# A change to a kernel

A Trainium2 kernel in Tile for eight cores. Each change is traced through the code before it is run; then its result is given, and at the end why.

## The inputs

From the reference program:

~~~python
D_MODEL = 1024
BATCH = 1
SEQ = 1024
DEPTH = 1
CHUNK = 64
Q_BLOCK = 128
HEAD_DIM = D_MODEL // 16
N_HEADS_DIFF = D_MODEL // 256
N_HEADS_SB = D_MODEL // 128
DIFF_QK_WIDTH = N_HEADS_DIFF * 2 * HEAD_DIM
DIFF_V_WIDTH = N_HEADS_DIFF * 2 * HEAD_DIM
SB_WIDTH = N_HEADS_SB * HEAD_DIM
N_BRANCHES = 2
IN_WIDTH = 2 * DIFF_QK_WIDTH + DIFF_V_WIDTH + 3 * SB_WIDTH + N_BRANCHES * D_MODEL
D_FF = ((8 * D_MODEL // 3 + 255) // 256) * 256
CONV_WIDTH = 3
N_BUCKETS = 32
MAX_DISTANCE = 128
NORM_EPS = 1e-6
kernel_name = "hybrid_diff_stickbreak_convffn_block"
_drawn_inputs = setup_float32
def setup_float32(seed: int = 0) -> dict:
    key = jax.random.key(0)
    ks = jax.random.split(key, 20)
    f32 = jnp.float32
    nrm = lambda k, shape, s: jax.random.normal(k, shape, f32) * s
    return {
        "x": nrm(ks[0], (BATCH, SEQ, D_MODEL), 1.0),
        "norm_mix_g": 1.0 + nrm(ks[1], (DEPTH, D_MODEL), 0.02),
        "w_in": nrm(ks[2], (DEPTH, D_MODEL, IN_WIDTH), D_MODEL ** -0.5),
        "diff_lambda_q1": nrm(ks[3], (DEPTH, HEAD_DIM), 0.1),
        "diff_lambda_k1": nrm(ks[4], (DEPTH, HEAD_DIM), 0.1),
        "diff_lambda_q2": nrm(ks[5], (DEPTH, HEAD_DIM), 0.1),
        "diff_lambda_k2": nrm(ks[6], (DEPTH, HEAD_DIM), 0.1),
        "diff_subln_g": 1.0 + nrm(ks[7], (DEPTH, 2 * HEAD_DIM), 0.02),
        "rel_bias": nrm(ks[8], (N_BUCKETS, N_HEADS_DIFF), 0.5),
        "w_branch_diff": nrm(ks[9], (DEPTH, DIFF_V_WIDTH, D_MODEL), DIFF_V_WIDTH ** -0.5),
        "w_branch_sb": nrm(ks[10], (DEPTH, SB_WIDTH, D_MODEL), SB_WIDTH ** -0.5),
        "w_out": nrm(ks[11], (DEPTH, D_MODEL, D_MODEL), D_MODEL ** -0.5),
        "norm_ffn_g": 1.0 + nrm(ks[12], (DEPTH, D_MODEL), 0.02),
        "w_ffn_up": nrm(ks[13], (DEPTH, D_MODEL, 2 * D_FF), D_MODEL ** -0.5),
        "ffn_conv_w": nrm(ks[14], (DEPTH, CONV_WIDTH, D_FF), CONV_WIDTH ** -0.5),
        "ffn_conv_b": nrm(ks[15], (DEPTH, D_FF), 0.02),
        "w_ffn_down": nrm(ks[16], (DEPTH, D_FF, D_MODEL), D_FF ** -0.5),
        "norm_final_g": 1.0 + nrm(ks[17], (D_MODEL,), 0.02),
    }
def setup_float32(seed=0):
    import zlib
    import numpy as np
    out = dict(_drawn_inputs(seed))
    spreads = {}
    factors = {'norm_mix_g': 2.876,
     'diff_lambda_q1': 4.769,
     'diff_lambda_k1': 3.463,
     'diff_lambda_q2': 8.0,
     'diff_subln_g': 6.245,
     'norm_ffn_g': 4.03,
     'ffn_conv_b': 5.586,
     'norm_final_g': 2.871}
    for name, (base, spread) in spreads.items():
        noise = np.random.default_rng([zlib.crc32(name.encode()), seed]).standard_normal(out[name].shape)
        drawn = base * np.exp(spread * noise) if base else spread * noise
        out[name] = __import__('jax').numpy.asarray(drawn.astype(out[name].dtype))
    for name, factor in factors.items():
        out[name] = (out[name] * factor).astype(out[name].dtype)
    return out
def setup_inputs():
    return {k: jnp.asarray(v).astype(jnp.bfloat16) for k, v in setup_float32(0).items()}
~~~

## The kernel

This version passes the check below. Parts that the changes do not touch are left out, as marked.

~~~python
import contextlib
import math
import numpy as np
import concourse.bass as bass
from concourse import mybir
from concourse.replica_groups import get_cc_xor_peer_info
BF = mybir.dt.bfloat16
F32 = mybir.dt.float32
ACT = mybir.ActivationFunctionType
ALU = mybir.AluOpType
AX = mybir.AxisListType
ET = mybir.EngineType
D = 1024
S = 1024
FF = 2816
FH = FF // 2
NT = FH // 128
EPS = 1e-6
NEG = -30000.0
GROUP = [list(range(8))]
def input_shard_spec():
    return {
        "x": (None, ("core_a", "core_b", "hbm"), None),
        "rel_bias": (None, ("core_a", "core_b")),
        "w_ffn_down": (None, "hbm", None),
    }
def _bucket(rel):
    n = abs(rel)
    v = n if n < 8 else min(8 + int(math.floor(2.0 * math.log2(n / 8.0) + 1e-9)), 15)
    return v + (16 if rel > 0 else 0)
def carve(region, off, shape, dt=BF):
    n = (2 if dt == F32 else 1) * int(np.prod(shape))
    v = region[:, off : off + n]
    if dt == F32:
        v = v.bitcast(F32)
    if len(shape) > 1:
        names = "abc"[: len(shape)]
        v = v.rearrange("p (%s) -> p %s" % (" ".join(names), " ".join(names)), **{k: d for k, d in zip(names, shape)})
    return v
def kernel(tc, ins, outs):
    nc = tc.nc
    pid = nc.partition_id()
    par = pid % 2
# ... lines 44 to 53 left out
    with contextlib.ExitStack() as es:
# ... lines 55 to 58 left out
        small = es.enter_context(tc.sbuf_pool(name="small", bufs=4))
        dram = es.enter_context(tc.tile_pool(name="dram", bufs=1, space=bass.MemoryType.DRAM))
        ps1 = es.enter_context(tc.psum_pool(name="ps1", bufs=1))
        def psA(shape=(128, 512), dt=F32):
            return ps1.tile(list(shape), dt, name="psA", tag="A", bufs=3)
        def psG(shape=(128, 512), dt=F32):
            return ps1.tile(list(shape), dt, name="psG", tag="G", bufs=1)
        def psS(shape=(128, 1024), dt=F32):
            return ps1.tile(list(shape), dt, name="psS", tag="S", bufs=2)
        RA = act.tile([128, 8192], BF, name="RA")
        RB = act.tile([128, 8192], BF, name="RB")
        wgm = wts.tile([128, 16384], BF, name="wgm")
        wbx = wts.tile([128, 16384], BF, name="wbx")
        wq = wts.tile([128, 8, 128], BF, name="wq")
        wk = wts.tile([128, 8, 128], BF, name="wk")
        wv = wts.tile([128, 8, 128], BF, name="wv")
        wa = wts.tile([128, 8, FH], BF, name="wa")
        wb = wts.tile([128, 8, FH], BF, name="wb")
# ... lines 77 to 82 left out
        xo = act.tile([128, D], BF, name="xo")
        rrow = act.tile([2, 8, 128], BF, name="rrow")
        qT = act.tile([128, S], BF, name="qT")
        kd = act.tile([128, S], BF, name="kd")
        ks = act.tile([128, S], BF, name="ks")
        V = act.tile([128, 3, 8, 64], BF, name="V")
        dV = act.tile([128, 8, 64], BF, name="dV")
        sp0 = act.tile([128, 2048], BF, name="sp0")
        tg = act.tile([128, 2048], BF, name="tg")
        RC = act.tile([128, 4096], BF, name="RC")
        asum = [carve(RC, 2048, [4, 512]), carve(RA, 0, [8, 512])]
        sp = [carve(sp0, 0, [4, 512]), carve(RA, 4096, [8, 512])]
        E = [carve(RC, 0, [4, 512]), carve(RB, 2048, [8, 512])]
        snd = act.tile([128, 8, 128], BF, name="snd")
        rcv = act.tile([128, 8, 128], BF, name="rcv")
        snds = act.tile([128, 8, 64], BF, name="snds")
        rcvs = act.tile([128, 8, 64], BF, name="rcvs")
        hown = act.tile([128, 8, 128], BF, name="hown")
        h2own = act.tile([128, 8, 132], BF, name="h2own")
        h2par = act.tile([128, 8, 132], BF, name="h2par")
        lst = act.tile([128, 8, 2], BF, name="lst")
        hx = act.tile([128, 8, 3, 2], BF, name="hx")
        hrem = act.tile([128, 8, 2], BF, name="hrem")
# ... lines 106 to 108 left out
        rpar = carve(wvf, 512, [128], F32)
        rrem = carve(wvf, 768, [2], F32)
# ... lines 111 to 114 left out
        dpsy = carve(RC, 1024, [2, 512])
        dprx = [carve(wq[:].rearrange("p a b -> p (a b)"), 512 * h, [512]) for h in range(2)]
        dpry = [carve(wk[:].rearrange("p a b -> p (a b)"), 512 * h, [512]) for h in range(2)]
        x1 = carve(RA, 4096, [D], F32)
        junk = act.tile([128, D], BF, name="junk")
        rb = carve(RA, 4096, [S], F32)
        manual = contextlib.ExitStack()
        manual.enter_context(tc.manual_schedule(engines={ET.PE, ET.Activation, ET.DVE, ET.Pool, ET.SP}))
        def wcols(off, n):
            return w_in[:, bass.ds(off, n)].rearrange("(k p) c -> p k c", p=128)
        gmr = const.tile([8, 128], BF, name="gmr")
        nc.scalar.dma_start(gmr[:], ins["norm_mix_g"][0].rearrange("(t f) -> t f", f=128))
        relb = const.tile([32, 1], BF, name="relb")
# ... lines 128 to 130 left out
        pre = const.tile([8, 1], BF, name="pre")
        nc.scalar.activation(pre[:], gmr[:, 0:1], ACT.Softplus)
        oh = const.tile([32, 384], BF, name="oh")
        bdr = dram.tile([1, 384], BF, name="bdr")
        bvec = const.tile([1, 384], BF, name="bvec")
        brev = const.tile([128, 256], BF, name="brev")
        brsrc = bass.AP(tensor=bdr[:].tensor, offset=bdr[:].offset, ap=[[1, 128], [1, 256]])
        nc.sync.dma_start(xo[:], x[:, :])
        nc.sync.dma_start(wq[:, :, 0:64], wcols(pid * 64, 64))
        nc.sync.dma_start(wq[:, :, 64:128], wcols(pid * 64 + 1536, 64))
        nc.sync.dma_start(wk[:, :, 0:64], wcols(pid * 64 + 512, 64))
        nc.sync.dma_start(wk[:, :, 64:128], wcols(pid * 64 + 2048, 64))
        coll = contextlib.ExitStack()
        cc = coll.enter_context(
            tc.collective(
                replica_groups=GROUP, alternate_barrier_sems=True, shared_outs=[hT, rrow[:], V[:, 1, :, :], rcvs[:], rcv[:]], sems=9
            )
        )
        srow, sv, sas, sad = cc.sems[5:9]
        ones = const.tile([128, 128], BF, name="ones")
        nc.vector.memset(ones[:], 1.0)
        ident = const.tile([128, 128], BF, name="ident")
        jrev = const.tile([128, 128], BF, name="jrev")
        tri = const.tile([128, 128], BF, name="tri")
        shf = const.tile([128, 128], BF, name="shf")
        shl = const.tile([128, 128], BF, name="shl")
# ... lines 157 to 166 left out
        mhalf = const.tile([128, 4], F32, name="mhalf")
        nc.vector.memset(mhalf[:], -0.5)
        epsc = const.tile([128, 1], F32, name="epsc")
        nc.vector.memset(epsc[:], EPS)
        vecs = const.tile([128, 128], BF, name="vecs")
        nc.gpsimd.memset(vecs[:], 0.0)
        warm = psG()
        for _ in range(14):
            nc.tensor.matmul(warm[:, 0:128], ones[:], ones[:], start=True, stop=True)
        gt = psA((128, 8), BF)
        nc.tensor.transpose(gt[:], gmr[:], ident[0:8, 0:8])
        gmc = const.tile([128, 8], F32, name="gmc")
        nc.vector.tensor_copy(gmc[:], gt[:])
        def rstd_from(ssq, scale, bias, width=1):
            s = small.tile([128, width], F32, name="std")
            nc.scalar.activation(s[:], ssq, ACT.Sqrt, bias=bias, scale=scale)
            r = small.tile([128, width], F32, name="rs_b")
            nc.vector.reciprocal(r[:], s[:])
            return r
        def table(func):
            nc.scalar.activation(pre[:], epsc[0:8, :], func)
        rs = const.tile([128, 8], F32, name="rs")
        pvs = {}
        def v_mm(j):
            pvs[j] = psS((128, 2, 64))
            for k in range(8):
                nc.tensor.matmul(pvs[j][:], hT[:, j, k, :], wv[:, k, :], start=k == 0, stop=k == 7)
        def v_out(j):
            nc.scalar.activation(V[:, 0:3:2, j, :], pvs.pop(j)[:], ACT.Identity, scale=rs[:, j : j + 1])
        def dv_half(h):
            j0 = 4 * h
            pd = psA((128, 4, 64))
            nc.tensor.matmul(pd[:], shf[:], V[:, 2, j0 : j0 + 4, :], start=True, stop=False)
            if j0 == 0:
                nc.tensor.matmul(pd[:, 1:4, :], shl[:], V[:, 2, 0:3, :], start=False, stop=True)
            else:
                nc.tensor.matmul(pd[:], shl[:], V[:, 2, j0 - 1 : j0 + 3, :], start=False, stop=True)
            nc.vector.tensor_copy(dV[:, j0 : j0 + 4, :], pd[:])
        def sb_z(h, i):
            nb = 4 * (h + 1)
            q0 = max(i * 128 - 512 * h, 0)
            pz = psA()
            nc.tensor.matmul(
                pz[:, q0:512], ks[:, i * 128 : (i + 1) * 128], qT[:, 512 * h + q0 : 512 * (h + 1)], start=True, stop=True
# ... lines 211 to 226 left out
        def sb_e(h, i):
            nb = 4 * (h + 1)
            q0 = max(i * 128 - 512 * h, 0)
            a0 = max((i + 1) * 128 - 512 * h, 0)
            pc = psA()
            nc.tensor.matmul(pc[:, q0:512], tri[:], sp[h][:, i, q0:512], start=True, stop=i == nb - 1)
            if i < nb - 1:
                nc.tensor.matmul(pc[:, a0:512], ones[:], asum[h][:, i, a0:512], start=False, stop=True)
            nc.scalar.activation(E[h][:, i, q0:512], pc[:, q0:512], ACT.Exp, scale=-1.0)
            if i >= 4 * h:
                blk = E[h][:, i, q0 : q0 + 128]
# ... lines 238 to 240 left out
        def sb_pv(j):
            h, c = j // 4, (j % 4) * 128
            po = psA((128, 64))
            for i in range(j, -1, -1):
                nc.tensor.matmul(po[:], E[h][:, i, c : c + 128], dV[:, i, :], start=i == j, stop=i == 0)
            nc.vector.tensor_tensor(snds[:, j, :], po[:], V[:, 2, j, :], ALU.add)
        def diff_s(j):
# ... lines 248 to 250 left out
            for c0 in range(0, n, 512):
# ... lines 252 to 256 left out
                if lo < hi:
                    off = 256 - (n - lo)
                    nc.tensor.matmul(
                        s[:, lo:hi], jrev[:], brev[:, off : off + hi - lo], start=False, stop=True, skip_group_check=True
                    )
            nm = small.tile([128, 1], F32, name="nm")
            nc.vector.tensor_reduce(nm[:], s[:, 0:n], AX.X, ALU.max, negate=True)
            return s, nm
        def diff_exp(j, s, nm):
            n = (j + 1) * 128
            p = work.tile([128, S], BF, name="p")
            rsum = small.tile([128, 1], F32, name="rsum")
            nc.scalar.activation(p[:, 0:n], s[:, 0:n], ACT.Exp, bias=nm[:], accum_out=rsum[:])
            return p, rsum
        def diff_t(j, p, rsum):
            pt = psA((128, 8, 128), BF)
            for i in range(j + 1):
                nc.tensor.transpose(pt[:, i, :], p[:, i * 128 : (i + 1) * 128], ident[:])
            pT = work.tile([128, 8, 128], BF, name="pT")
            nc.vector.tensor_copy(pT[:, 0 : j + 1, :], pt[:, 0 : j + 1, :])
            ri = small.tile([128, 1], F32, name="ri")
            nc.vector.reciprocal(ri[:], rsum[:])
            return pT, ri
        def diff_pv(j, pT, ri):
            po = psA((128, 128))
            for i in range(j + 1):
                nc.tensor.matmul(po[:], pT[:, i, :], V[:, 0:2, i, :], start=i == 0, stop=i == j)
            nc.vector.tensor_scalar(snd[:, j, :], po[:], ri[:], None, ALU.mult)
        class Gate:
            def __init__(self, c, ps=psG):
                self.c, self.ps, self.k = c, ps, 0
            def step(self, n=8):
                c = self.c
                if self.k == 0:
                    self.pg = self.ps()
                for k in range(self.k, min(self.k + n, 8)):
                    nc.tensor.matmul(self.pg[:], hown[:, k, :], wg[:, k, c * 512 : (c + 1) * 512], start=k == 0, stop=k == 7)
                self.k = min(self.k + n, 8)
            def act(self):
                assert self.k == 8
                nc.scalar.activation(tg[:, self.c * 512 : (self.c + 1) * 512], self.pg[:], ACT.Tanh, scale=rhalf[:])
        nc.gpsimd.tensor_copy(oh[:], ohf)
        pts = [psS((128, 4, 128), BF), psS((128, 4, 128), BF)]
        for k in range(8):
            nc.tensor.transpose(pts[k // 4][:, k % 4, :], xo[:, k * 128 : (k + 1) * 128], ident[:])
        def keep_warm(n):
            for _ in range(n):
                nc.tensor.matmul(warm[:], ident[:], xo[:, 0:512], start=True, stop=True)
        keep_warm(3)
        ssq = small.tile([128, 1], F32, name="ssq")
        nc.scalar.activation(junk[:], xo[:], ACT.Square, accum_out=ssq[:])
        ro = const.tile([128, 1], F32, name="ro")
        incs = []
        pieces = ((0, 1), (1, 2), (2, 4), (4, 6), (6, 8))
        for n, (k0, k1) in enumerate(pieces):
# ... lines 312 to 321 left out
            if n == 3:
                rhl = const.tile([128, 2], BF, name="rhl")
                nc.vector.tensor_copy(rhl[:, 0:1], ro[:])
                nc.vector.tensor_tensor(rhl[:, 1:2], ro[:], rhl[:, 0:1], ALU.subtract)
                prt = psA((2, 128), BF)
                nc.tensor.transpose(prt[:], rhl[:], ident[:])
                rtwo = const.tile([2, 128], BF, name="rtwo")
# ... lines 329 to 332 left out
            incs.append(
                cc.remote_dma_broadcast_einops(
                    hT[:, :, ks2, :].rearrange("p r k t -> p r (k t)"),
                    hown[:, ks2, :].rearrange("p k t -> p (k t)"),
                    remote_sem=cc.sems[n],
                    repeat="R p f -> S p R f",
                )
            )
        rhalf = const.tile([128, 1], F32, name="rhalf")
        nc.vector.tensor_scalar(rhalf[:], ro[:], 0.5, None, ALU.mult)
        bps = psA((1, 384))
        nc.tensor.matmul(bps[:], relb[:], oh[:], start=True, stop=True)
        nc.scalar.copy(bvec[:], bps[:])
        keep_warm(5)
        nc.vector.tensor_tensor(shf[:], shf[:], ident[:], ALU.subtract)
        nc.vector.memset(kd[64:128, :], 0.0)
        nc.vector.memset(ks[0:64, :], 0.0)
        def load_wg(c):
            nc.sync.dma_start(
                wg[:, :, c * 256 : (c + 1) * 256],
                w_in[:, 3072 + c * 256 : 3072 + (c + 1) * 256].rearrange("(k p) c -> p k c", p=128),
            )
        nc.sync.dma_start(bdr[:], bvec[:])
        nc.sync.dma_start(wv[:, :, 0:64], wcols(pid * 64 + 1024, 64))
        nc.sync.dma_start(wv[:, :, 64:128], wcols(pid * 64 + 2560, 64))
        nc.sync.dma_start(brev[:], brsrc)
        for c in range(8):
            load_wg(c)
        cw = ins["ffn_conv_w"][0]
        for j in range(3):
            nc.sync.dma_start(
                vecs[j * NT : (j + 1) * NT, :],
                cw[j, bass.ds(par * FH, FH)].rearrange("(t f) -> t f", f=128),
            )
        nc.sync.dma_start(
            vecs[33:44, :], ins["ffn_conv_b"][0, bass.ds(par * FH, FH)].rearrange("(t f) -> t f", f=128)
        )
        nc.sync.dma_start(vecs[52:60, :], ins["norm_ffn_g"][0].rearrange("(t f) -> t f", f=128))
        nc.sync.dma_start(vecs[60:61, :], ins["diff_subln_g"][:, :])
        lamv = const.tile([128, 4, 64], BF, name="lamv")
        for n, nm in enumerate(("diff_lambda_q1", "diff_lambda_k1", "diff_lambda_q2", "diff_lambda_k2")):
            nc.sync.dma_start(lamv[:, n, :], ins[nm][0:1, :].broadcast_to([128, 64]))
        def load_up(t0, t1):
            n = (t1 - t0) * 128
            for w, base in ((wa, 0), (wb, FF)):
                nc.sync.dma_start(
                    w[:, :, t0 * 128 : t1 * 128],
                    wup[:, bass.ds(par * FH + (base + t0 * 128), n)].rearrange("(k p) c -> p k c", p=128),
                )
        pqk = [psA(), psA(), psA(), psG()]
        def row_scale():
            cc.wait_inc(srow, incr, acquire=[rrow[:]])
            prb = psS()
            for h in range(2):
# ... lines 387 to 390 left out
            for j in range(8):
                nc.tensor.matmul(prc[:, j : j + 1], rrow[:, j, :], ones[0:2, 0:1], start=True, stop=True)
            nc.scalar.copy(rb[:, 0:512], prb[:, 0:512])
            nc.scalar.copy(rs[:], prc[:])
            nc.scalar.copy(rb[:, 512:1024], prb[:, 512:1024])
        for n, (k0, k1) in enumerate(pieces):
            cc.wait_inc(cc.sems[n], incs[n], acquire=[hT[:, :, k0:k1, :]])
            for g in range(4):
                for k in range(k0, k1):
# ... lines 400 to 404 left out
        def q_out(h):
            cs = slice(h * 512, (h + 1) * 512)
            nc.vector.scalar_tensor_tensor(qT[:, cs], pqk[2 * h][:], 0.125, rb[:, cs], ALU.mult, ALU.mult)
        def ks_out(h):
            cs = slice(h * 512, (h + 1) * 512)
            nc.vector.tensor_tensor(ks[64:128, cs], pqk[2 * h + 1][64:128, :], rb[64:128, cs], ALU.mult)
        def kd_out(h):
            cs = slice(h * 512, (h + 1) * 512)
            nc.vector.tensor_tensor(kd[0:64, cs], pqk[2 * h + 1][0:64, :], rb[0:64, cs], ALU.mult)
# ... lines 414 to 426 left out
        for j in range(6):
# ... lines 428 to 431 left out
            if j > 0:
                g0.step(2 if j > 2 else 1)
        for arm in tc.SwitchCoreId([ET.Pool], n=128):
            p = get_cc_xor_peer_info(arm.logical, 1)
# ... lines 436 to 441 left out
        for w, nm in ((wbs, "w_branch_sb"), (wbd, "w_branch_diff")):
            for k in range(0, 4, 2):
                nc.sync.dma_start(
                    w[:, k : k + 2, :], ins[nm][0, k * 128 : (k + 2) * 128, :].rearrange("(k p) c -> p k c", p=128)
                )
        for k in range(0, 8, 2):
            nc.sync.dma_start(
                wo[:, k : k + 2, :], ins["w_out"][0, k * 128 : (k + 2) * 128, :].rearrange("(k p) c -> p k c", p=128)
            )
        nc.gpsimd.memset(hrem[:], 0.0)
        nc.gpsimd.memset(rrem, 0.0)
        nc.gpsimd.memset(onesf, 1.0)
        nc.gpsimd.memset(h2own[:], 0.0)
# ... lines 455 to 457 left out
        def S_(j):
            sts[j] = diff_s(j)
        def X_(j):
            sts[j] = diff_exp(j, *sts[j])
        def T_(j):
            sts[j] = diff_t(j, *sts[j])
        def P_(j):
            diff_pv(j, *sts.pop(j))
# ... lines 466 to 477 left out
        sb_e(1, 3)
        cc.wait_inc(sv, 16, acquire=[V[:, 1, :, :]])
        T_(7)
        S_(5)
# ... lines 482 to 527 left out
        nc.vector.memset(wa[:, 0, 0:1], 0.0)
        vt = psA((128, 128), BF)
        nc.tensor.transpose(vt[:], vecs[:], ident[:])
        cols = const.tile([128, 64], F32, name="cols")
        nc.vector.tensor_copy(cols[:], vt[:, 0:64])
        nc.vector.tensor_scalar(cols[:, 60:61], cols[:, 60:61], 0.8, None, ALU.mult)
        cwcol = lambda j, t: cols[:, j * NT + t : j * NT + t + 1]
        cbcol = lambda t: cols[:, 33 + t : 34 + t]
        lp = const.tile([128, 2, 64], F32, name="lp")
        nc.vector.tensor_tensor(lp[:, 0, :], lamv[:, 0, :], lamv[:, 1, :], ALU.mult)
        nc.vector.tensor_tensor(lp[:, 1, :], lamv[:, 2, :], lamv[:, 3, :], ALU.mult)
        ls = const.tile([128, 2], F32, name="ls")
        nc.vector.tensor_reduce(ls[:], lp[:], AX.X, ALU.add)
        le = const.tile([128, 2], F32, name="le")
        nc.scalar.activation(le[:], ls[:], ACT.Exp)
        nlam = const.tile([128, 1], F32, name="nlam")
        nc.vector.tensor_tensor(nlam[:], le[:, 1:2], le[:, 0:1], ALU.subtract)
        nc.vector.tensor_scalar(nlam[:], nlam[:], -0.2, None, ALU.add)
        cc.wait_inc(sad, inc, acquire=[rcv[:]])
        cc.wait_inc(sas, incs, acquire=[rcvs[:]])
        coll.close()
        gfin = [carve(snd[:].rearrange("p a b -> p (a b)"), 0, [512]), carve(RA, 7168, [512])]
        def load_gfin(c):
            nc.sync.dma_start(
                gfin[c],
                ins["norm_final_g"][c * 512 : (c + 1) * 512].rearrange("(o d) -> o d", o=1).broadcast_to([128, 512]),
            )
        table(ACT.Sqrt)
        load_up(0, 2)
        load_gfin(0)
        load_up(2, 4)
        load_up(4, 6)
        load_up(6, 8)
        g2 = Gate(2)
        g2.step()
        g3 = Gate(3, psA)
        g3.step(4)
        yT = carve(RB, 3072, [8, 128], BF)
        pt2 = psA((128, 4, 128), BF)
        for i in range(4):
            nc.tensor.transpose(pt2[:, i, :], rcvs[:, 2 * i : 2 * i + 2, :], ident[:])
        nc.scalar.copy(yT[:, 4:8, :], pt2[:])
        g3.step()
        gat = carve(wgm, 0, [8, D], BF)
        coll = contextlib.ExitStack()
        cc = coll.enter_context(
            tc.collective(
                replica_groups=GROUP,
                alternate_barrier_sems=True,
                shared_outs=[h2par[:], hrem[:], rpar, rrem, *(b[:] for b in dprx + dpry), gat],
                sems=16,
            )
        )
        sa, sh, sd0, sd1, se0, se1, se2, sgx, sgv, sgy, sgz, sgw, sgu, sr, srh, sd2 = cc.sems
        rv = rcv[:].rearrange("p (h n) f -> p h n f", n=2)
        od = carve(RB, 0, [4, 128], F32)
        sq = carve(RB, 1024, [4, 128], F32)
        s4 = small.tile([128, 4], F32, name="s4")
        for h in (slice(0, 2), slice(2, 4)):
            for a, b in ((slice(0, 64), slice(64, 128)), (slice(64, 128), slice(0, 64))):
                nc.vector.scalar_tensor_tensor(od[:, h, a], rv[:, h, 1, b], nlam[:], rv[:, h, 0, a], ALU.mult, ALU.add)
        for i in range(2):
            nc.scalar.activation(sq[:, i, :], od[:, i, :], ACT.Square, accum_out=s4[:, i : i + 1])
        nc.vector.tensor_tensor(sq[:, 2:4, :], od[:, 2:4, :], od[:, 2:4, :], ALU.mult)
        nc.vector.tensor_reduce(s4[:, 2:4], sq[:, 2:4, :], AX.X, ALU.add)
        r4 = rstd_from(s4[:], 1.0 / 128, epsc[:], 4)
        ydn = carve(RB, 2048, [4, 128], BF)
        for h in (slice(0, 2), slice(2, 4)):
            nc.vector.tensor_tensor(ydn[:, h, :], od[:, h, :], r4[:, h].unsqueeze(2).broadcast_to([128, 2, 128]), ALU.mult)
        g2.act()
        g3.act()
        table(ACT.Sqrt)
        bst = psS()
        bs = [bst[:, 0:512], bst[:, 512:1024]]
        def branch(dst, w, c, o):
            for i in range(4):
                nc.tensor.matmul(dst[c], yT[:, o + i, :], w[:, i, c * 512 : (c + 1) * 512], start=i == 0, stop=i == 3)
        branch(bs, wbs, 0, 4)
        pt1 = psA((128, 4, 128), BF)
        for i in range(4):
            nc.tensor.transpose(pt1[:, i, :], ydn[:, i, :], ident[:])
        branch(bs, wbs, 1, 4)
        nc.vector.tensor_scalar(yT[:, 0:4, :], pt1[:], cols[:, 60:61], None, ALU.mult)
        bdt = [psA(), psA()]
        bd = [t[:] for t in bdt]
        branch(bd, wbd, 0, 0)
        branch(bd, wbd, 1, 0)
        m1 = carve(RB, 4096, [2, D], BF)
        mT = carve(RA, 6144, [8, 128], BF)
        for c in range(2):
            cs = slice(c * 512, (c + 1) * 512)
            nc.vector.scalar_tensor_tensor(m1[:, 0, cs], tg[:, 1024 + c * 512 : 1536 + c * 512], 1.0, bs[c], ALU.add, ALU.mult)
        for c in range(2):
            cs = slice(c * 512, (c + 1) * 512)
            nc.vector.scalar_tensor_tensor(m1[:, 1, cs], tg[:, cs], 1.0, bd[c], ALU.add, ALU.mult)
            pm = psA((128, 4, 128))
            for h in range(2):
                for i in range(4):
# ... lines 626 to 628 left out
                    )
            nc.scalar.copy(mT[:, 4 * c : 4 * c + 4, :], pm[:])
        ox = [psA(), psA()]
        ups = {}
        def wout(c, k0, k1):
            for k in range(k0, k1):
                nc.tensor.matmul(ox[c][:], mT[:, k, :], wo[:, k, c * 512 : (c + 1) * 512], start=k == 0, stop=k == 7)
        def up_own(t, k0=0, k1=8, half=(0, 1)):
            fs = slice(t * 128, (t + 1) * 128)
            for n in half:
                v, w = ups[t][n], (wa, wb)[n]
                for k in range(k0, k1):
                    nc.tensor.matmul(
                        v[:, 132:260], w[:, k, fs], h2own[:, k, 2:130] if t < 4 else h2on[:, k, :], start=k == 0, stop=k == 7, skip_group_check=True
                    )
        def up_tiles(t):
            if t % 2 == 0 and t < NT - 1:
                pu = psS()
                ups[t] = (pu[:, 0:260], pu[:, 512:772], pu[:, 384:512])
            else:
                ups[t] = ((psG if t % 4 == 1 else psA)()[:, 0:260], psA()[:, 0:260])
        x1b = carve(RA, 7168, [2, 512], BF)
        sx = small.tile([128, 3], F32, name="sx")
        s1 = small.tile([128, 2], F32, name="s1")
        def x1b_part(n):
            c, o, w = ((0, 0, 512), (1, 0, 256), (1, 256, 256))[n]
            nc.vector.scalar_tensor_tensor(
                x1b[:, c, o : o + w], ox[c][:, o : o + w], 0.5, xo[:, c * 512 + o : c * 512 + o + w], ALU.mult, ALU.add
            )
            nc.scalar.activation(junk[:, 0:w], x1b[:, c, o : o + w], ACT.Square, accum_out=sx[:, n : n + 1])
        def x1_full(c):
            cs = slice(c * 512, (c + 1) * 512)
            nc.vector.scalar_tensor_tensor(x1[:, cs], ox[c][:], 0.5, xo[:, cs], ALU.mult, ALU.add)
        def h2_raw(c):
            tr = psA((128, 4, 128), BF)
            for i in range(4):
                nc.tensor.transpose(tr[:, i, :], x1b[:, c, i * 128 : (i + 1) * 128], ident[:])
            nc.vector.tensor_tensor(
                h2own[:, 4 * c : 4 * c + 4, 2:130],
                tr[:],
                cols[:, 52 + 4 * c : 56 + 4 * c].unsqueeze(2).broadcast_to([128, 4, 128]),
                ALU.mult,
            )
# ... lines 672 to 692 left out
        up_own(3, 0, 4)
        nc.vector.tensor_scalar(dgf, ident[:], r1[:], None, ALU.mult)
        up_own(0, 4, 8)
        rps = ups[0][2]
        nc.tensor.matmul(rps, onesf, dgf, start=True, stop=True, skip_group_check=True)
        nc.scalar.copy(rown, rps)
        table(ACT.Gelu)
        nc.vector.tensor_copy(rall[:, 132:260], rown)
# ... lines 701 to 703 left out
        for arm in tc.SwitchCoreId([ET.Pool], n=128):
            c = arm.logical % 8
            p = get_cc_xor_peer_info(arm.logical, 1)
            cc.remote_dma(
                h2par[:], h2own[:], remote_sem=sa, pid=p.peer_pid, routing_id=p.peer_routing_id, dma_engine_mask=p.peer_dma_mask
            )
            nxt = (c + 1, c + 2) if c % 2 == 1 and c < 7 else ()
            def halo(dst, src, sem):
                for d in nxt:
                    q = get_cc_xor_peer_info(arm.logical, c ^ d)
                    m = q.peer_dma_mask
                    cc.remote_dma(
                        dst, src, remote_sem=sem, pid=q.peer_pid, routing_id=q.peer_routing_id, dma_engine_mask=m & -m
                    )
            halo(hrem[:], lst[:], sh)
            cc.remote_dma(
                rpar, rown, remote_sem=sr, pid=p.peer_pid, routing_id=p.peer_routing_id, dma_engine_mask=p.peer_dma_mask
            )
            halo(rrem, rown[:, 126:128], srh)
            cc.wait_inc(sa, 16, acquire=[h2par[:]])
            if c >= 2:
                cc.wait_inc(sh, 1, acquire=[hrem[:]])
            cc.wait_inc(sr, 16, acquire=[rpar])
            if c >= 2:
                cc.wait_inc(srh, 1, acquire=[rrem])
        def halo_pair(cat, own, rem, par_):
            nc.vector.tensor_copy(cat[0], own)
            nc.vector.tensor_copy(cat[1], rem)
            nc.vector.tensor_copy(cat[2], par_)
        halo_pair([hx[:, :, n, :] for n in range(3)], lst[:], hrem[:], h2par[:, :, 128:130])
        nc.vector.tensor_copy(h2par[:, :, 0:2], hx[:, :, bass.ds(par, 1), :].rearrange("p k o c -> p k (o c)"))
        nc.vector.tensor_copy(h2par[:, :, 130:132], hx[:, :, bass.ds(par + 1, 1), :].rearrange("p k o c -> p k (o c)"))
        h2on = carve(RA, 0, [8, 128])
        h2pn = carve(RA, 1056, [8, 132])
        nc.vector.tensor_tensor(h2on, h2own[:, :, 2:130], rown.unsqueeze(1).broadcast_to([128, 8, 128]), ALU.mult)
        nc.vector.tensor_copy(rall[:, 2:130], rpar)
        halo_pair([rx[:, n, :] for n in range(3)], rown[:, 126:128], rrem, rpar[:, 126:128])
        nc.vector.tensor_copy(rall[:, 0:2], rx[:, bass.ds(par, 1), :].rearrange("p o c -> p (o c)"))
        nc.vector.tensor_copy(rall[:, 130:132], rx[:, bass.ds(par + 1, 1), :].rearrange("p o c -> p (o c)"))
        nc.gpsimd.tensor_tensor(h2pn, h2par[:], rall[:, 0:132].unsqueeze(1).broadcast_to([128, 8, 132]), ALU.mult)
        nc.vector.memset(wa[:, 0, 1024:1025], 0.0)
        load_up(8, 11)
        for t0 in range(0, NT, 2):
            t1 = min(t0 + 2, NT)
            nc.sync.dma_start(wdn[:, t0:t1, :], wdown[t0 * 128 : t1 * 128, :].rearrange("(t p) c -> p t c", p=128))
        load_gfin(1)
        manual.close()
        gl = carve(wgm, 8192, [NT, 2, 128], BF)
        rmid = rall.rearrange("p (a b) -> p a b", a=2)[:, :, 2:130]
        def up_par(t):
            fs = slice(t * 128, (t + 1) * 128)
            va, vb = ups[t][0:2]
            for v, w in ((va, wa), (vb, wb)):
                for k in range(8):
                    nc.tensor.matmul(
                        v[:, 0:132], w[:, k, fs], (h2par[:] if t < 4 else h2pn)[:, k, :], start=k == 0, stop=k == 7, skip_group_check=True
                    )
            ua = va.rearrange("p (a b) -> p a b", a=2)
            ub = vb.rearrange("p (a b) -> p a b", a=2)[:, :, 2:130]
            if t < 4:
                uf = carve(RB, 1024 + 520 * (t % 2), [260], F32)
                nc.vector.tensor_tensor(uf, va, rall, ALU.mult)
                ua = uf.rearrange("p (a b) -> p a b", a=2)
                uc = carve(RB, 2064 + 512 * (t % 2), [2, 128], F32)
                nc.vector.tensor_tensor(uc, ub, rmid, ALU.mult)
                ub = uc
            cv = carve(RB, 512 * (t % 2), [2, 128], F32)
            nc.scalar.activation(cv, ua[:, :, 2:130], ACT.Identity, bias=cbcol(t), scale=cwcol(2, t))
            nc.vector.scalar_tensor_tensor(cv, ua[:, :, 1:129], cwcol(1, t), cv, ALU.mult, ALU.add)
            nc.vector.scalar_tensor_tensor(cv, ua[:, :, 0:128], cwcol(0, t), cv, ALU.mult, ALU.add)
            g1 = carve(RB, 3088 + 256 * (t % 2), [2, 128], BF)
            nc.scalar.activation(g1, cv, ACT.Gelu)
            nc.vector.tensor_tensor(gl[:, t, :, :], g1, ub, ALU.mult)
        def up_next(t):
            up_tiles(t)
            up_own(t)
        for t in range(3):
            up_par(t)
        for t in range(4, NT):
            up_next(t)
            up_par(t - 1)
        up_par(NT - 1)
        tail = contextlib.ExitStack()
        tail.enter_context(tc.manual_schedule(engines={ET.PE, ET.Activation, ET.DVE, ET.Pool, ET.SP}))
        dx0, xa, xb = psS((128, 512)), psS((128, 256)), psA((128, 256))
        dy = [psA()]
        def down(dst, o, w, slot, ts=range(NT)):
            for t in ts:
                nc.tensor.matmul(
                    dst,
                    gl[:, t, bass.ds(slot, 1), :].rearrange("p o f -> p (o f)"),
                    wdn[:, t, o : o + w],
                    start=t == 0,
                    stop=t == NT - 1,
                )
        waf = wa[:].rearrange("p a b -> p (a b)")
        yx = carve(RB, 5120, [D], F32)
        finx = carve(RB, 7168, [D], BF)
        yy = carve(wgm, 11008, [D], F32)
        fin = carve(RB, 4096, [D], BF)
        hs = [slice(0, 512), slice(512, 1024)]
        def add_x(o, w, d):
            nc.vector.tensor_tensor(yx[:, o : o + w], d[:], x1[:, o : o + w], ALU.add)
        class Norm:
            def __init__(self, y, got, off):
                self.y, self.got = y, got
                self.yg = carve(waf, off, [D], F32)
                self.sy = small.tile([128, 3], F32, name="sy")
                self.s2 = small.tile([128, 3], F32, name="s2")
            def part(self, n):
                c, o, w = ((0, 0, 512), (1, 0, 256), (1, 256, 256))[n]
                v = self.y[:, c * 512 + o : c * 512 + o + w]
                nc.vector.tensor_tensor(v, v, self.got[c][:, o : o + w], ALU.add)
                self.square(n)
            def square(self, n):
                o, w = ((0, 512), (512, 256), (768, 256))[n]
                nc.scalar.activation(junk[:, o : o + w], self.y[:, o : o + w], ACT.Square, accum_out=self.sy[:, n : n + 1])
            def weight(self, o, w):
                g = gfin[o // 512][:, o % 512 : o % 512 + w]
                nc.vector.tensor_tensor(self.yg[:, o : o + w], self.y[:, o : o + w], g, ALU.mult)
            def total(self, n):
                s2, sy = self.s2, self.sy
                if n == 0:
                    nc.vector.tensor_scalar(s2[:, 0:1], sy[:, 0:1], 1.0 / D, EPS, ALU.mult, ALU.add)
                else:
                    nc.vector.scalar_tensor_tensor(
                        s2[:, n : n + 1], sy[:, n : n + 1], 1.0 / D, s2[:, n - 1 : n], ALU.mult, ALU.add
                    )
            def rstd_start(self):
                self.std = small.tile([128, 1], F32, name="stdn")
                nc.scalar.activation(self.std[:], self.sy[:, 2:3], ACT.Sqrt, bias=self.s2[:, 1:2], scale=1.0 / D)
            def rstd_end(self):
                self.r = small.tile([128, 1], F32, name="rn")
                nc.vector.reciprocal(self.r[:], self.std[:])
            def scale(self, f):
                for v in (slice(0, 512), slice(512, 640)):
                    nc.vector.tensor_scalar(f[:, v], self.yg[:, v], self.r[:], None, ALU.mult)
                v = slice(640, 1024)
                nc.scalar.activation(f[:, v], self.yg[:, v], ACT.Identity, scale=self.r[:])
        def send(arm, x, dst, src, sem):
            p = get_cc_xor_peer_info(arm.logical, x)
            cc.remote_dma(dst, src, remote_sem=sem, pid=p.peer_pid, routing_id=p.peer_routing_id, dma_engine_mask=p.peer_dma_mask)
        def rank0_total(arm, ranks):
            return sum(get_cc_xor_peer_info(arm.logical + r, r).peer_dma_mask.bit_count() for r in ranks)
        down(dx0[:], 0, 512, par)
        nc.scalar.copy(dpsx[:, 0, :], dx0[:])
        table(ACT.Sqrt)
        add_x(0, 512, dx0)
        down(xa[:], 512, 256, par)
        nc.scalar.copy(dpsx[:, 1, 0:256], xa[:])
        add_x(512, 256, xa)
        down(xb[:], 768, 256, par)
        nc.scalar.copy(dpsx[:, 1, 256:512], xb[:])
        add_x(768, 256, xb)
        for arm in tc.SwitchCoreId([ET.Pool], n=128):
            for dst, src, sem in (
                (dprx[0], dpsx[:, 0, :], sd0),
                (dprx[1][:, 0:256], dpsx[:, 1, 0:256], sd1),
                (dprx[1][:, 256:512], dpsx[:, 1, 256:512], sd2),
            ):
                if arm.logical % 2 == 0:
                    send(arm, 1, dst, src, sem)
                else:
                    cc.wait_inc(sem, 16, acquire=[dst])
        nx = Norm(yx, dprx, 0)
        nx.part(0)
        nx.total(0)
        nx.weight(0, 512)
        nx.part(1)
        nx.part(2)
        nx.total(1)
        nx.rstd_start()
        nx.weight(512, 512)
        nx.rstd_end()
        ya, yb = psG((128, 256)), psA((128, 256))
        down(dy[0][:], 0, 512, 1 - par)
        nc.scalar.copy(dpsy[:, 0, :], dy[0][:])
        for arm in tc.SwitchCoreId([ET.Pool], n=128):
            if arm.logical % 2 == 1:
                send(arm, 1, dpry[0][:], dpsy[:, 0, :], se0)
            else:
                cc.wait_inc(se0, 16, acquire=[dpry[0][:]])
        down(ya[:], 512, 256, 1 - par)
        nx.scale(finx)
        nc.scalar.copy(dpsy[:, 1, 0:256], ya[:])
        down(yb[:], 768, 256, 1 - par, range(0, 5))
        nc.tensor.matmul(dy[0][:], ident[:], dpry[0][:], start=False, stop=True, skip_group_check=True)
        down(yb[:], 768, 256, 1 - par, range(5, NT))
        nc.scalar.copy(dpsy[:, 1, 256:512], yb[:])
        ny = Norm(yy, dpry, 2048)
        for arm in tc.SwitchCoreId([ET.Pool], n=128):
            c = arm.logical % 8
            if c % 2 == 1:
                send(arm, c, gat[:, c, :], finx, sgx if c < 4 else sgv)
                send(arm, 1, dpry[1][:, 0:256], dpsy[:, 1, 0:256], se1)
                send(arm, 1, dpry[1][:, 256:512], dpsy[:, 1, 256:512], se2)
            else:
                cc.wait_inc(se1, 16, acquire=[dpry[1][:, 0:256]])
                if c == 0:
                    cc.wait_inc(sgx, rank0_total(arm, (1, 3)), acquire=[gat[:, 0:4, :]])
                cc.wait_inc(se2, 16, acquire=[dpry[1][:, 256:512]])
            if c == 0:
                cc.wait_inc(sgv, rank0_total(arm, (5, 7)), acquire=[gat[:, 4:8, :]])
        nc.tensor.matmul(ya[:], ident[:], dpry[1][:, 0:256], start=False, stop=True, skip_group_check=True)
        for k in range(1, 8, 2):
            nc.sync.dma_start(out[k * 128 : (k + 1) * 128, :], gat[:, k, :])
        nc.vector.tensor_tensor(yy[:, 0:512], dy[0][:], x1[:, 0:512], ALU.add)
        ny.square(0)
        ny.weight(0, 512)
        nc.vector.tensor_tensor(yy[:, 512:768], ya[:], x1[:, 512:768], ALU.add)
        ny.square(1)
        nc.vector.tensor_tensor(yy[:, 768:1024], yb[:], x1[:, 768:1024], ALU.add)
        ny.total(0)
        ny.weight(512, 256)
        ny.part(2)
        ny.total(1)
        ny.weight(768, 256)
        ny.rstd_start()
        ny.rstd_end()
        ny.scale(fin)
        nc.sync.dma_start(out[0:128, :], fin)
        for arm in tc.SwitchCoreId([ET.Pool], n=128):
            c = arm.logical % 8
            if c in (2, 4, 6):
                send(arm, c, gat[:, c, hs[0]], fin[:, hs[0]], sgy if c == 2 else sgz)
                send(arm, c, gat[:, c, hs[1]], fin[:, hs[1]], sgu if c == 2 else sgw)
            if c == 0:
                cc.wait_inc(sgy, rank0_total(arm, (2,)), acquire=[gat[:, 2, hs[0]]])
                cc.wait_inc(sgu, rank0_total(arm, (2,)), acquire=[gat[:, 2, hs[1]]])
                cc.wait_inc(sgz, rank0_total(arm, (4, 6)), acquire=[gat[:, 4:8, hs[0]]])
                cc.wait_inc(sgw, rank0_total(arm, (4, 6)), acquire=[gat[:, 4:8, hs[1]]])
        for k, h, e in ((2, 0, nc.sync), (2, 1, nc.scalar), (4, 0, nc.sync), (6, 0, nc.scalar), (4, 1, nc.sync), (6, 1, nc.scalar)):
            e.dma_start(out[k * 128 : (k + 1) * 128, hs[h]], gat[:, k, hs[h]])
        tail.close()
        coll.close()
~~~

## The check

Each version is built for the chip and then run in the instruction-level simulator with its race detector on. The run must end, and the outputs must be finite and agree with the reference within bounds. A version can fail by a data race, a semaphore race, a deadlock, NaN or inf, wrong values, a read of memory that it has not written, or a refusal by the build. The simulator fills memory that was never written with NaN and refuses most reads of bytes that still belong to an earlier tile. Tile gives a tile its slot at its first write; tiles of one tag take their slots in the order in which the code first writes them, while other ready work may be reordered; a deadlock over slots is found when the kernel is built.

## Change 1, to the kernel above

~~~diff
--- before.py
+++ after.py
@@ -569,16 +569,17 @@
         nc.scalar.copy(yT[:, 4:8, :], pt2[:])
         g3.step()
         gat = carve(wgm, 0, [8, D], BF)
+        gy = carve(wgm, 13056, [3, D + 2], BF)
         coll = contextlib.ExitStack()
         cc = coll.enter_context(
             tc.collective(
                 replica_groups=GROUP,
                 alternate_barrier_sems=True,
-                shared_outs=[h2par[:], hrem[:], rpar, rrem, *(b[:] for b in dprx + dpry), gat],
-                sems=16,
+                shared_outs=[h2par[:], hrem[:], rpar, rrem, *(b[:] for b in dprx + dpry), gat, gy],
+                sems=15,
             )
         )
-        sa, sh, sd0, sd1, se0, se1, se2, sgx, sgv, sgy, sgz, sgw, sgu, sr, srh, sd2 = cc.sems
+        sa, sh, sd0, sd1, se0, se1, se2, sgx, sgv, sgy, sgz, sgw, sr, srh, sd2 = cc.sems
         rv = rcv[:].rearrange("p (h n) f -> p h n f", n=2)
         od = carve(RB, 0, [4, 128], F32)
         sq = carve(RB, 1024, [4, 128], F32)
@@ -805,9 +806,8 @@
         def add_x(o, w, d):
             nc.vector.tensor_tensor(yx[:, o : o + w], d[:], x1[:, o : o + w], ALU.add)
         class Norm:
-            def __init__(self, y, got, off):
-                self.y, self.got = y, got
-                self.yg = carve(waf, off, [D], F32)
+            def __init__(self, y, got, yg, r):
+                self.y, self.got, self.yg, self.r = y, got, yg, r
                 self.sy = small.tile([128, 3], F32, name="sy")
                 self.s2 = small.tile([128, 3], F32, name="s2")
             def part(self, n):
@@ -833,13 +833,13 @@
                 self.std = small.tile([128, 1], F32, name="stdn")
                 nc.scalar.activation(self.std[:], self.sy[:, 2:3], ACT.Sqrt, bias=self.s2[:, 1:2], scale=1.0 / D)
             def rstd_end(self):
-                self.r = small.tile([128, 1], F32, name="rn")
                 nc.vector.reciprocal(self.r[:], self.std[:])
-            def scale(self, f):
+            @staticmethod
+            def scale(f, src, r):
                 for v in (slice(0, 512), slice(512, 640)):
-                    nc.vector.tensor_scalar(f[:, v], self.yg[:, v], self.r[:], None, ALU.mult)
+                    nc.vector.tensor_scalar(f[:, v], src[:, v], r[:], None, ALU.mult)
                 v = slice(640, 1024)
-                nc.scalar.activation(f[:, v], self.yg[:, v], ACT.Identity, scale=self.r[:])
+                nc.scalar.activation(f[:, v], src[:, v], ACT.Identity, scale=r[:])
         def send(arm, x, dst, src, sem):
             p = get_cc_xor_peer_info(arm.logical, x)
             cc.remote_dma(dst, src, remote_sem=sem, pid=p.peer_pid, routing_id=p.peer_routing_id, dma_engine_mask=p.peer_dma_mask)
@@ -865,17 +865,11 @@
                     send(arm, 1, dst, src, sem)
                 else:
                     cc.wait_inc(sem, 16, acquire=[dst])
-        nx = Norm(yx, dprx, 0)
+        ya, yb = psG((128, 256)), psA((128, 256))
+        nx = Norm(yx, dprx, carve(waf, 0, [D], F32), small.tile([128, 1], F32, name="rn"))
         nx.part(0)
         nx.total(0)
         nx.weight(0, 512)
-        nx.part(1)
-        nx.part(2)
-        nx.total(1)
-        nx.rstd_start()
-        nx.weight(512, 512)
-        nx.rstd_end()
-        ya, yb = psG((128, 256)), psA((128, 256))
         down(dy[0][:], 0, 512, 1 - par)
         nc.scalar.copy(dpsy[:, 0, :], dy[0][:])
         for arm in tc.SwitchCoreId([ET.Pool], n=128):
@@ -883,20 +877,29 @@
                 send(arm, 1, dpry[0][:], dpsy[:, 0, :], se0)
             else:
                 cc.wait_inc(se0, 16, acquire=[dpry[0][:]])
+        nx.part(1)
+        nx.part(2)
+        nx.total(1)
+        nx.rstd_start()
+        nx.weight(512, 512)
+        nx.rstd_end()
         down(ya[:], 512, 256, 1 - par)
-        nx.scale(finx)
         nc.scalar.copy(dpsy[:, 1, 0:256], ya[:])
-        down(yb[:], 768, 256, 1 - par, range(0, 5))
+        nx.scale(finx, nx.yg, nx.r)
+        down(yb[:], 768, 256, 1 - par)
+        nc.scalar.copy(dpsy[:, 1, 256:512], yb[:])
         nc.tensor.matmul(dy[0][:], ident[:], dpry[0][:], start=False, stop=True, skip_group_check=True)
-        down(yb[:], 768, 256, 1 - par, range(5, NT))
-        nc.scalar.copy(dpsy[:, 1, 256:512], yb[:])
-        ny = Norm(yy, dpry, 2048)
+        yb16 = carve(RB, 0, [D + 2], BF)
+        ny = Norm(yy, dpry, yb16, yb16[:, D : D + 2].bitcast(F32))
         for arm in tc.SwitchCoreId([ET.Pool], n=128):
             c = arm.logical % 8
             if c % 2 == 1:
-                send(arm, c, gat[:, c, :], finx, sgx if c < 4 else sgv)
+                if c < 4:
+                    send(arm, c, gat[:, c, :], finx, sgx)
                 send(arm, 1, dpry[1][:, 0:256], dpsy[:, 1, 0:256], se1)
                 send(arm, 1, dpry[1][:, 256:512], dpsy[:, 1, 256:512], se2)
+                if c > 4:
+                    send(arm, c, gat[:, c, :], finx, sgv)
             else:
                 cc.wait_inc(se1, 16, acquire=[dpry[1][:, 0:256]])
                 if c == 0:
@@ -920,19 +923,21 @@
         ny.weight(768, 256)
         ny.rstd_start()
         ny.rstd_end()
-        ny.scale(fin)
-        nc.sync.dma_start(out[0:128, :], fin)
         for arm in tc.SwitchCoreId([ET.Pool], n=128):
             c = arm.logical % 8
-            if c in (2, 4, 6):
-                send(arm, c, gat[:, c, hs[0]], fin[:, hs[0]], sgy if c == 2 else sgz)
-                send(arm, c, gat[:, c, hs[1]], fin[:, hs[1]], sgu if c == 2 else sgw)
+            sem = {2: sgy, 4: sgz, 6: sgw}.get(c)
+            if sem is not None:
+                i = c // 2 - 1
+                send(arm, c, gy[:, i, 0:768], yb16[:, 0:768], sem)
+                send(arm, c, gy[:, i, 768:], yb16[:, 768:], sem)
             if c == 0:
-                cc.wait_inc(sgy, rank0_total(arm, (2,)), acquire=[gat[:, 2, hs[0]]])
-                cc.wait_inc(sgu, rank0_total(arm, (2,)), acquire=[gat[:, 2, hs[1]]])
-                cc.wait_inc(sgz, rank0_total(arm, (4, 6)), acquire=[gat[:, 4:8, hs[0]]])
-                cc.wait_inc(sgw, rank0_total(arm, (4, 6)), acquire=[gat[:, 4:8, hs[1]]])
-        for k, h, e in ((2, 0, nc.sync), (2, 1, nc.scalar), (4, 0, nc.sync), (6, 0, nc.scalar), (4, 1, nc.sync), (6, 1, nc.scalar)):
-            e.dma_start(out[k * 128 : (k + 1) * 128, hs[h]], gat[:, k, hs[h]])
+                for r, sem in ((2, sgy), (4, sgz), (6, sgw)):
+                    cc.wait_inc(sem, 2 * rank0_total(arm, (r,)), acquire=[gy[:, r // 2 - 1, :]])
+        ny.scale(fin, yb16, ny.r)
+        nc.sync.dma_start(out[0:128, :], fin)
+        for k in (2, 4, 6):
+            g = gy[:, k // 2 - 1, :]
+            Norm.scale(gat[:, k, :], g, g[:, D : D + 2].bitcast(F32))
+            nc.sync.dma_start(out[k * 128 : (k + 1) * 128, :], gat[:, k, :])
         tail.close()
         coll.close()
~~~

### Trace

1. The diff, hunk by hunk.
- `gy = carve(wgm, 13056, [3, D + 2], BF)`: a new view in `wgm`, added to `shared_outs`. `sems` goes from 16 to 15, and `sgu` is dropped.
- `Norm.__init__` takes `yg` and `r` from the caller. `rstd_end` writes the given `r`. `scale` becomes static with `(f, src, r)`.
- `ya, yb` (tags G and A) are created earlier. `nx.part(1)` through `nx.weight(512, 512)` move behind `down(dy[0]...)` and the `se0` switch. `nx.scale` moves behind the copy of `ya`.
- `down(yb...)` is no longer split around the identity matmul into `dy[0]`.
- `ny` gets `yb16 = carve(RB, 0, [D + 2], BF)`, whose last two elements hold `r` as fp32.
- Odd cores above 4 send `finx` after the `se1`/`se2` sends.
- Cores 2, 4 and 6 send unscaled `yb16` with its `r` to `gy` in two pieces on one semaphore each. Core 0 scales into `gat` even slots, and the stores go whole-row on SP.

2. Space in `wgm` (16384 elements). `gat` is 0 to 8192. `gl` is 8192 + 11·256 = 11008. `yy` is 1024 fp32, 11008 to 13056. `gy` is 3·1026 = 3078, 13056 to 16134. There is no overlap and the end is in bounds.

3. Do remote writes to `gy` meet a late reader of the gate weights? `wg` columns fill `wgm`, and the last printed readers are `g2.step()` and `g3.step()`, both before the second `tc.collective` is entered. `g2.act()` and `g3.act()` read PSUM and `rhalf`, nothing of `wgm`. `gat` sits on weights of the same kind, and `gy` is declared in the same `shared_outs` list, so its entry handshake covers both. The definition of `wg` is left out; `load_wg` and `Gate` show 8 by 2048.

4. Space in `RB`. `yb16` is 0 to 1026. In the tail `fin` is 4096 to 5120, `yx` 5120 to 7168 and `finx` 7168 to 8192. The latest earlier tenants are `cv` (0 to 1024) and `uf` from 1024; `uf` is used only for t < 4. All their readers feed `gl`, which the down products read before any `ny.weight`. The dependencies on the `RB` tile are tracked. No conflict.

5. Alignment and legality of the fp32 views. `yb16[:, 1024:1026]` starts at byte 2048 of `RB`. For `gy`, slot i starts at byte 26112 + 2052·i, and `r` lies 2048 further: 28160, 30212, 32264, each a multiple of 4. The Trainium skill's SBUF page asks for a start at a multiple of the element size, so each holds relative to the region's start. `[128, 1]` fp32 is a legal pointer scalar for `tensor_scalar` and for the ACTIVATE scale. `ny.weight` multiplies fp32 `yy` by bf16 `gfin` into bf16; it is elementwise, with no accumulation. `Norm.scale` applies `[:]` to tiles and views alike.

6. Semaphore list: sa, sh, sd0, sd1, se0, se1, se2, sgx, sgv, sgy, sgz, sgw, sr, srh, sd2 makes 15, which matches `sems=15`. No printed line still uses `sgu`.

7. Final exchange counts. Core 2 gives i = 0 and `sgy`; core 4 gives i = 1 and `sgz`; core 6 gives i = 2 and `sgw`. Each sends columns 0 to 768 and 768 to 1026 on the one semaphore. Can core 0 pass on a mix of the two sends' increments? The wait is `2 * rank0_total(arm, (r,))`, the whole of both sends, with one sender and no intermediate wait. Every engine's increment of both is needed, so the partial-count hazard of a shared DMA semaphore does not arise. `acquire` names `gy[:, r // 2 - 1, :]`, slots 0, 1 and 2, which are the slots read for k = 2, 4, 6.

8. Is the source ready at each send? Columns 0 to 768 need `ny.weight(0, 512)` and `ny.weight(512, 256)`. Columns 768 to 1026 need `ny.weight(768, 256)` and `rstd_end`, which writes the last two through the fp32 view. All come before the switch in program order, on tracked bytes. `ny.scale(fin, yb16, ny.r)` afterwards only reads `yb16`, and nothing writes it again.

9. Cores other than 0 also run the three `Norm.scale` calls, since they stand outside the switch. Who wrote `gy` there? No peer did; the bytes hold gate weights from `load_wg` in the same tile `wgm`. They are written, finite bf16 numbers. Viewed as fp32, the upper half is a finite weight of about 0.03, so the scale is finite and the products are small. Those cores already stored weights from even `gat` slots; the rank 0 result is the one that is gathered.

10. `gat` even slots are now written locally by DVE (0 to 640) and ACT (640 to 1024). Remote writers target only `gat[:, c, :]` for c = 1, 3, 5, 7. The earlier stores read only odd k. The acquires of `gat[:, 0:4, :]` and `gat[:, 4:8, :]` precede on core 0's Pool. The bytes are disjoint, and each store follows the scale it reads.

11. Moved `nx` work on an odd core. Pool waits `sd0`, `sd1`, `sd2`, then sends `dpsy[:, 0, :]`. ACT does the part 0 square, the `dpsy` copy, then parts 1 and 2. Even cores send the `sd` data before waiting for `se0`, so neither side waits on the other in a ring. `nx.weight(512, 512)` still precedes `nx.scale`, and `rstd_end` precedes it too.

12. PSUM. Tag A first writes run `xb`, `dy[0]`, `yb` across 3 slots; tag G gets `ya`. The early creation of `ya, yb` does not alter first-write order. `dy[0]`'s identity matmul uses `start=False`; does a `start=True` clear its bank in between? `down(ya)` and `down(yb)` are in other slots, each a separate bank, so the bits of `dy[0]` stay set. The same holds for `ya` with `dpry[1][:, 0:256]`. The ACT copies of `dy[0]`, `ya` and `yb` are ordered with those matmuls and the later DVE reads by tile dependencies.

13. Odd send order. Cores 1 and 3 send `finx` then `se1`, `se2`; cores 5 and 7 send `se1`, `se2`, then `finx`. Core 0 waits `se1`, `sgx` (from 1 and 3), `se2`, `sgv` (from 5 and 7). No odd core waits after its sends on core 0 there, so no cycle forms. Later, cores 2, 4 and 6 wait only on their own odd partners before sending.

14. Values. Core 0 computes (bf16 of y·g)·r, then bf16; this is one extra rounding of about 2^-9, relative. The `r` formula is unchanged. Row mapping is `out[k*128]` from slot k // 2 - 1, which is right for 2, 4 and 6.

15. Does moving fp32 `r` as two bf16 elements damage it? Source and destination dtypes are equal, so nothing is cast and the bits travel raw. The low half read as bf16 can show a NaN pattern by chance, but no arithmetic reads it as bf16: `scale` takes columns up to 1024. Only a check on DMA payloads by dtype could object, and nothing printed shows one.

16. Weighing. No fault was found that is certain. The riskiest new access is core 0's read of `gy`, closed by `cc.wait_inc(sem, 2 * rank0_total(arm, (r,)), acquire=[gy[:, r // 2 - 1, :]])`. The remaining doubt is the bit-pattern payload and the unseen carves of `wgm`. The forecast is that the version passes.

Verdict before the run: it passes the check (chance of passing: 80 in 100).

### Result

The version produced NaN or inf.

~~~text
concourse.bass_interp.WorkerFailure: Worker process crashed during simulation: 7 (exit code 1)
Worker 7 raised bass_rust.NonfiniteError: RB_122 has 2 nan elements, 0.006056201550387597%
~~~

## Trying a fix

Step 15 names this fault. On `RB_122`, 2 elements at 0.0060562% mean 33024 read, or 128 × 258: `yb16[:, 768:]`, whose last two columns are fp32 `r`. The mapping of worker 7 to a sender is unprinted. The repair must send `r` as fp32; an fp32 view does.

~~~diff
--- before.py
+++ after.py
@@ -930,5 +930,5 @@
                 i = c // 2 - 1
                 send(arm, c, gy[:, i, 0:768], yb16[:, 0:768], sem)
-                send(arm, c, gy[:, i, 768:], yb16[:, 768:], sem)
+                send(arm, c, gy[:, i, 768:].bitcast(F32), yb16[:, 768:].bitcast(F32), sem)
             if c == 0:
                 for r, sem in ((2, sgy), (4, sgz), (6, sgw)):
~~~

The piece becomes 129 fp32 elements. Each of the first 128 takes its exponent from a finite odd-column bf16 value, and the last is the finite `r`. Columns 768 and the starts in `gy` are even, so alignment holds. Bytes, the two sends and the doubled count stay as they are. Left are the slice bitcasts as remote operands, and the final waits and values on core 0, which the stopped run may not have reached; both look sound. Chance of passing: 88 in 100.

The patched version passed the check.

The run confirms that the fp32 view of the second piece passes, and with it the waits and values on core 0; the patched version was not run on a chip. The patch only quiets the check: the same bytes move, with the same sends and counts, and nothing is given up. "The repair must send `r` as fp32" is too strong: two bf16 parts, as in `rhl`, would also carry it to about 16 bits, if core 0 added them.

## Why change 1 failed

The rule, which the two runs bear out, is that the simulator judges a DMA's source by the operand's dtype. The low half of an fp32 `r` is 16 arbitrary mantissa bits, and 254 of 65536 such patterns are bf16 NaN. Before the change the last exchange sent `fin`, which holds computed bf16 values, and `r` stayed in its own fp32 tile.

The Trainium skill makes a DMA cast only where the two dtypes differ or the destination is float32r, and here both are bf16, so the bits arrive intact and core 0 reads them as fp32. On a chip nothing is harmed: only the checker objects (not run).

The trace in hindsight. Step 15 went wrong. It named the exact event, "The low half read as bf16 can show a NaN pattern by chance", then dismissed it with "Only a check on DMA payloads by dtype could object, and nothing printed shows one." The check itself names NaN or inf as a failure, and the chance was left uncounted: with evenly spread low bits, 128 partitions on each of cores 2, 4 and 6 make about 1.5 NaN patterns expected. Step 8 checked that the two columns are written, but not what they look like in the send's dtype.

Other wording fails too. Steps 11 and 13 treat `cc.wait_inc` as a wait executed before later sends; step 10 places the acquires on core 0's Pool. By default it executes nothing itself and holds later accesses of the acquired buffers. The orders that the version needs survive through those buffers: core 0's scale of `gy` is held by `acquire=[gy[:, r // 2 - 1, :]]`, and the odd cores' `finx` by their reads of `dprx`. Step 11's claim that Pool waits for `sd1` and `sd2` before it sends `dpsy[:, 0, :]` does not hold: that send reads no byte of `dprx`, and it needs no such order.

To carry over. When fp32 values are packed into a bf16 buffer and sent through a bf16 access pattern, count the chance that a low half is a bf16 NaN: the simulator tests a DMA source in the operand's dtype even where the copy only moves bits.
